# A change to a kernel

A Trainium2 kernel in Tile. Each change is traced through the code before it is run; then its result is given, and at the end why.

## The inputs

From the reference program:

~~~python
D_MODEL = 1024
BATCH = 1
SEQ = 2048
DEPTH = 2
N_A_LAYERS = DEPTH // 2
N_B_LAYERS = DEPTH - N_A_LAYERS
GLA_HEADS = 4
GLA_KEY_DIM = D_MODEL // 2
GLA_VAL_DIM = D_MODEL
GLA_HEAD_K = GLA_KEY_DIM // GLA_HEADS
GLA_HEAD_V = GLA_VAL_DIM // GLA_HEADS
GLA_GATE_RANK = 16
GLA_GATE_NORMALIZER = 16.0
GLA_CHUNK = 64
GLA_SPLITS = [GLA_KEY_DIM, 2 * GLA_KEY_DIM, 2 * GLA_KEY_DIM + GLA_VAL_DIM, 2 * GLA_KEY_DIM + 2 * GLA_VAL_DIM]
GLA_IN_DIM = 2 * GLA_KEY_DIM + 2 * GLA_VAL_DIM + GLA_GATE_RANK
SB_HEADS = 16
SB_HEAD_DIM = D_MODEL // SB_HEADS
SB_WIDTH = SB_HEADS * SB_HEAD_DIM
SB_QBLOCK = 128
RMS_EPS = 1e-6
kernel_name = 'yoco_gla_stickbreaking_adaln'
_first_inputs = setup_inputs
_narrow_inputs = setup_inputs
~~~

The reference program's inputs, by name, type and shape:

~~~text
x: float32 [1, 2048, 1024]
c: float32 [1, 1024]
norm_gain: float32 [2, 1024]
w_ada: float32 [2, 1024, 3072]
b_ada: float32 [2, 3072]
gla_w_in: float32 [1, 1024, 3088]
gla_w_gk2: float32 [1, 16, 512]
gla_b_gk: float32 [1, 512]
gla_o_gain: float32 [1, 256]
gla_w_out: float32 [1, 1024, 1024]
kv_gain: float32 [1024]
kv_w_ada: float32 [1024, 2048]
kv_b_ada: float32 [2048]
w_kv: float32 [1024, 2048]
sb_w_in: float32 [1, 1024, 2048]
sb_w_out: float32 [1, 1024, 1024]
final_gain: float32 [1024]
~~~

## The kernel

This version passes the check below.

~~~python
from contextlib import ExitStack, nullcontext
import numpy as np
import concourse.bass as bass
import concourse.tile as tile
from concourse import mybir
from concourse._compat import with_exitstack
F32 = mybir.dt.float32
F32R = mybir.dt.float32r
AF = mybir.ActivationFunctionType
ALU = mybir.AluOpType
PSUM = bass.MemoryType.PSUM
DRAM = bass.MemoryType.DRAM
P = 128
D = 1024
KT = D // P
SEQ = 2048
TG = 512
NG = SEQ // TG
GH = 4
GV = 256
SBP = 8
EPS = 1e-6
GAINS = (("norm_gain", 16), ("kv_gain", 8), ("final_gain", 8), ("o_gain", 2))
VECS = GAINS + (("c", 8), ("b_ada", 48), ("kv_b_ada", 16), ("b_gk", 4))
GN = 16.0
QS = 128.0 ** -0.5
SCALE_B = 64.0 ** -0.5
@with_exitstack
def yoco_kernel(ctx: ExitStack, tc: tile.TileContext, I: dict, O: dict):
    nc = tc.nc
    cpool = ctx.enter_context(tc.tile_pool(name="cpool", bufs=1))
    act = ctx.enter_context(tc.tile_pool(name="act", bufs=12))
    wraw = ctx.enter_context(tc.tile_pool(name="wraw", bufs=3))
    wsp = ctx.enter_context(tc.tile_pool(name="wsp", bufs=10))
    m4 = ctx.enter_context(tc.tile_pool(name="m4", bufs=14))
    m2 = ctx.enter_context(tc.tile_pool(name="m2", bufs=22))
    pl = ctx.enter_context(tc.tile_pool(name="pl", bufs=4, space=PSUM))
    pz = ctx.enter_context(tc.tile_pool(name="pz", bufs=2, space=PSUM))
    pw = ctx.enter_context(tc.tile_pool(name="pw", bufs=2, space=PSUM))
    po = pl
    dram = ctx.enter_context(tc.tile_pool(name="dram", bufs=1, space=DRAM))
    def t2(name, dt=F32):
        return m2.tile([P, TG], dt, tag="m2", name=name)
    def t4(name, shape, dt=F32):
        return m4.tile(shape, dt, tag="m4", name=name)
    def tact(name):
        return act.tile([P, 2, TG], F32R, tag="act", name=name)
    def bank(pool, name):
        return pool.tile([P, 512], F32, tag=pool.name, name=name)
    PE, ACT, DVE = mybir.EngineType.PE, mybir.EngineType.Activation, mybir.EngineType.DVE
    ctx.enter_context(tc.manual_schedule(engines={PE}))
    ident = cpool.tile([P, P], F32, tag="ident", name="ident")
    nc.gpsimd.memset(ident, 1.0)
    nc.gpsimd.affine_select(ident, ident, pattern=[[-1, P]], compare_op=ALU.is_equal,
                            fill=0.0, base=0, channel_multiplier=1)
    mean_d = cpool.tile([P, P], F32, tag="mean_d", name="mean_d")
    nc.vector.memset(mean_d, 1.0 / D)
    mean_v = cpool.tile([P, P], F32, tag="mean_v", name="mean_v")
    nc.vector.memset(mean_v, 1.0 / GV)
    ones = cpool.tile([P, 1], F32, tag="ones", name="ones")
    nc.vector.memset(ones, 1.0)
    epsc = cpool.tile([P, 1], F32, tag="epsc", name="epsc")
    nc.vector.memset(epsc, EPS)
    vecs = cpool.tile([P, sum(n for _, n in VECS)], F32, tag="vecs", name="vecs")
    nc.sync.dma_start(vecs, I["vecs"])
    off, V = 0, {}
    for name, n in VECS:
        V[name] = vecs[:, off:off + n]
        off += n
    gains = vecs[:, 0:sum(n for _, n in GAINS)]
    nc.vector.tensor_scalar(gains, gains, -0.5, None, op0=ALU.mult)
    c_col, b_ada, norm_gain = V["c"], V["b_ada"], V["norm_gain"]
    kv_b_ada, kv_gain, final_gain = V["kv_b_ada"], V["kv_gain"], V["final_gain"]
    b_gk, o_gain = V["b_gk"], V["o_gain"]
    s_col = cpool.tile([P, KT], F32, tag="s_col", name="s_col")
    nc.scalar.activation(s_col, c_col, AF.Sigmoid)
    nc.vector.tensor_tensor(s_col, s_col, c_col, op=ALU.mult)
    mods = {}
    def load_half(name, src, hf):
        raw = wraw.tile([P, 4, 256], F32, tag="wraw", name=f"wr_{name}_{hf}")
        nc.sync.dma_start(raw, src[:, 4 * hf:4 * hf + 4, :])
        hi = wsp.tile([P, 4, 256], F32R, tag="wsp", name=f"wh_{name}_{hf}")
        lo = wsp.tile([P, 4, 256], F32R, tag="wsp", name=f"wl_{name}_{hf}")
        return raw, hi, lo
    def load_split(name, src):
        out = []
        for hf in range(2):
            raw, hi, lo = load_half(name, src, hf)
            nc.scalar.activation(hi, raw, AF.Copy)
            nc.vector.tensor_tensor(lo, raw, hi.bitcast(F32), op=ALU.subtract)
            out += [(hi[:, j], lo[:, j]) for j in range(4)]
        return out
    def load_scaled(name, src, out, a):
        for hf in range(2):
            raw, hi, lo = load_half(name, src, hf)
            out += [(hi[:, j], lo[:, j]) for j in range(4)]
            for j in range(4):
                kt = 4 * hf + j
                s = a[:, kt:kt + 1]
                with relaxed(100):
                    nc.scalar.activation(hi[:, j], raw[:, j], AF.Copy, scale=s)
                    nc.vector.scalar_tensor_tensor(lo[:, j], raw[:, j], s, hi[:, j].bitcast(F32),
                                                 op0=ALU.mult, op1=ALU.subtract)
                yield
    def mm3(out, w, blk, x, order=range(KT), first=True, last=True):
        end = len(order) - 1
        for i, kt in enumerate(order):
            hi, lo = w[kt]
            hi = hi[:, blk * P:(blk + 1) * P]
            lo = lo[:, blk * P:(blk + 1) * P]
            nc.tensor.matmul(out, hi, x[kt][0], start=first and i == 0, stop=False)
            nc.tensor.matmul(out, hi, x[kt][1], start=False, stop=False)
            nc.tensor.matmul(out, lo, x[kt][0], start=False, stop=last and i == end)
            yield
    def urgent():
        return tc.high_priority(offset=1000)
    def relaxed(n):
        return tc.high_priority(offset=-n) if n else nullcontext()
    def result(gen):
        while True:
            try:
                next(gen)
            except StopIteration as e:
                return e.value
    def run(gen):
        for _ in gen:
            pass
    def chain(*gens):
        for x in gens:
            yield from x
    def pause(n):
        for _ in range(n):
            yield
    def weave(main, *sides):
        for i, _ in enumerate(main):
            for gen, start, every in sides:
                if i >= start and (i - start) % every == 0:
                    next(gen, None)
    class Sumsq:
        def __init__(self, name, n=TG, later=0):
            self.name, self.n, self.acc = name, n, t2(f"ss_{name}")[:, 0:n]
            self.count, self.later = 0, later
        def add(self, x):
            i, self.count = self.count, self.count + 1
            with relaxed(self.later):
                if i == 0:
                    nc.scalar.activation(self.acc, x, AF.Square)
                else:
                    s = t2(f"sq_{self.name}_{i}")[:, 0:self.n]
                    nc.scalar.activation(s, x, AF.Square)
                    nc.vector.tensor_tensor(self.acc, self.acc, s, op=ALU.add)
    def sumsq_steps(name, xs, later=0):
        ss = Sumsq(name, later=later)
        for x in xs:
            ss.add(x)
            yield
        return ss.acc
    def rstd(name, sq, mean, n=TG):
        ms = bank(po, f"ms_{name}")[:, 0:n]
        sq = sq if isinstance(sq, list) else [sq]
        for i, x in enumerate(sq):
            nc.tensor.matmul(ms, mean, x, start=i == 0, stop=i == len(sq) - 1)
        r = t2(f"r_{name}")[:, 0:n]
        q = t2(f"rq_{name}")[:, 0:n]
        nc.scalar.activation(r, ms, AF.Ln, bias=epsc)
        nc.scalar.activation(r, r, AF.Exp, scale=-0.5)
        nc.scalar.activation(q, r, AF.Square)
        nc.vector.scalar_tensor_tensor(q, ms, epsc, q, op0=ALU.add, op1=ALU.mult)
        nc.vector.scalar_tensor_tensor(r, q, -3.0, r, op0=ALU.add, op1=ALU.mult)
        return r
    def split(hi, lo, src):
        nc.scalar.activation(hi, src, AF.Copy)
        nc.vector.tensor_tensor(lo, src, hi.bitcast(F32), op=ALU.subtract)
        return hi, lo
    def ada_rows(name, w, j, pool):
        acc = t4(f"aa_{name}_{j}", [P, D])
        for kt in range(KT):
            raw = pool.tile([P, D], F32, tag=pool.name, name=f"wa_{name}_{j}_{kt}")
            nc.sync.dma_start(raw, w[kt * P:(kt + 1) * P, j * D:(j + 1) * D])
            s = s_col[:, kt:kt + 1]
            if kt == 0:
                nc.vector.tensor_scalar(acc, raw, s, None, op0=ALU.mult)
            else:
                nc.vector.scalar_tensor_tensor(acc, raw, s, acc, op0=ALU.mult, op1=ALU.add)
            yield
        return acc
    def ada_sum(pc, acc):
        for f in range(8):
            nc.tensor.matmul(pc[:, f:f + 1], acc[:, f * P:(f + 1) * P], ones, start=True, stop=True)
    def new_cond(name, n):
        mods[name] = cpool.tile([P, 8 * n], F32, tag=f"cond_{name}", name=f"cond_{name}")
        return mods[name]
    def ada(name, w, b, j0, n):
        cond = new_cond(name, n)
        for j in range(n):
            acc = yield from ada_rows(name, w, j0 + j, wraw)
            for _ in range(3):
                yield
            pc = bank(po, f"pc_{name}_{j}")
            ada_sum(pc, acc)
            nc.vector.tensor_tensor(cond[:, 8 * j:8 * j + 8], pc[:, 0:8],
                                    b[:, 8 * (j0 + j):8 * (j0 + j) + 8], op=ALU.add)
            yield
    def modulation(name, gain, cond):
        a = cpool.tile([P, KT], F32, tag=f"a_{name}", name=f"a_{name}")
        nc.vector.scalar_tensor_tensor(a, cond[:, 8:16], 1.0, gain, op0=ALU.add, op1=ALU.mult)
        return a, cond[:, 0:8]
    x1_d = [dram.tile([P, KT, TG], F32, tag=f"x1_{g}", name=f"x1_{g}") for g in range(NG)]
    xn_d = [dram.tile([P, KT, 2, TG], F32, tag=f"xn_{g}", name=f"xn_{g}") for g in range(NG)]
    og_d = [dram.tile([P, SBP, TG], F32, tag=f"og_{g}", name=f"og_{g}") for g in range(NG)]
    def load_x(g, i, name="x"):
        t = t4(f"{name}_{g}_{i}", [P, 2, TG])
        nc.sync.dma_start(t, I["x"][g][:, 2 * i:2 * i + 2, :])
        return [t[:, 0], t[:, 1]]
    def normed_in(T):
        r = rstd(f"x{T.g}", T.ss, mean_d)
        yield
        yield
        for i in range(4):
            xs = load_x(T.g, i, "xx")
            for j in range(2):
                modulate(T, 2 * i + j, xs[j], r)
                yield
    def new_h(g, kt):
        name = f"h_{g}_{kt}"
        return tact(name) if kt < 4 else t4(name, [P, 2, TG], F32R)
    def modulate(T, kt, src, r):
        a, b = mods["l0m"]
        h = new_h(T.g, kt)
        xn = t2(f"xn_{T.g}_{kt}")
        nc.vector.tensor_tensor(xn, src, r, op=ALU.mult)
        nc.scalar.activation(xn, xn, AF.Identity, bias=b[:, kt:kt + 1], scale=a[:, kt:kt + 1])
        T.hs.append(split(h[:, 0], h[:, 1], xn))
    def start():
        T = start_group(0)
        w = I["w_ada"][0]
        rows = [ada_rows("l0", w, j, act) for j in range(2)]
        xs, sq = [], []
        for i in range(4):
            xs += load_x(0, i)
            for kt in (2 * i, 2 * i + 1):
                sq.append(t2(f"sq_x0_{kt}"))
                nc.scalar.activation(sq[kt], xs[kt], AF.Square)
        for _ in range(6):
            next(rows[0])
        r = rstd("x0", sq, mean_d)
        cond, pcs = new_cond("l0", 2), []
        for j in range(2):
            acc = result(rows[j])
            if j:
                gate_weights()
                ahead.append(next(blocks))
            pcs.append(bank(po, f"pc_l0_{j}"))
            ada_sum(pcs[j], acc)
        for j in range(2):
            cols = slice(8 * j, 8 * j + 8)
            nc.vector.tensor_tensor(cond[:, cols], pcs[j][:, 0:8], b_ada[:, cols], op=ALU.add)
        a, b = mods["l0m"] = modulation("l0", norm_gain[:, 0:8], cond)
        def scaled(kt):
            h = new_h(0, kt)
            xn = t2(f"xn_0_{kt}")
            nc.vector.scalar_tensor_tensor(xn, xs[kt], a[:, kt:kt + 1], r, op0=ALU.mult, op1=ALU.mult)
            nc.scalar.activation(h[:, 0], xn, AF.Identity, bias=b[:, kt:kt + 1])
            return h, xn
        ready = [scaled(0)]
        for kt in range(KT):
            if kt + 1 < KT:
                ready.append(scaled(kt + 1))
            h, xn = ready[kt]
            nc.vector.scalar_tensor_tensor(h[:, 1], xn, b[:, kt:kt + 1], h[:, 0].bitcast(F32),
                                           op0=ALU.add, op1=ALU.subtract)
            T.hs.append((h[:, 0], h[:, 1]))
        return T
    masks = cpool.tile([P, 2, TG], mybir.dt.bfloat16, tag="masks", name="masks")
    nc.gpsimd.memset(masks, 1.0)
    nc.gpsimd.memset(masks[:, 0].rearrange("p (c t) -> p c t", t=64)[:, :, 0:1], 0.0)
    nc.gpsimd.memset(masks[:, 1].rearrange("p (c t) -> p c t", t=128)[:, :, 0:1], 0.0)
    states = [t4(f"state{i}", [P, GH, GV]) for i in range(2)]
    nc.gpsimd.memset(states[0], 0.0)
    lrw = cpool.tile([P, KT, 32], F32R, tag="lrw", name="lrw")
    gk2 = cpool.tile([96, 512], F32R, tag="gk2", name="gk2")
    def gate_weights():
        raw = m2.tile([P, KT, 16], F32, tag="m2", name="lrw_raw")
        nc.sync.dma_start(raw, I["w_lr"])
        raw2 = m2.tile([96, 512], F32, tag="m2", name="gk2_raw")
        nc.sync.dma_start(raw2, I["w_gk2"])
        with urgent():
            nc.scalar.activation(lrw[:, :, 0:16], raw, AF.Copy)
            nc.vector.tensor_tensor(lrw[:, :, 16:32], raw, lrw[:, :, 0:16].bitcast(F32), op=ALU.subtract)
            nc.scalar.activation(gk2, raw2, AF.Copy)
            nc.vector.tensor_tensor(gk2[64:96], raw2[64:96], gk2[64:96].bitcast(F32), op=ALU.subtract)
    def gate_low_rank(T):
        pr = bank(po, f"plr_{T.g}")
        for kt in range(KT):
            nc.tensor.matmul(pr[0:32], lrw[:, kt], T.hs[kt][0], start=kt == 0, stop=False)
            nc.tensor.matmul(pr[0:32], lrw[:, kt], T.hs[kt][1], start=False, stop=kt == KT - 1)
            yield
        T.lr = t2(f"lr_{T.g}", F32R)
        with urgent():
            hi, lo, again = T.lr[0:32], T.lr[32:64], T.lr[64:96]
            nc.scalar.activation(hi, pr[0:32], AF.Copy)
            nc.scalar.activation(again, pr[0:32], AF.Copy)
            nc.vector.tensor_tensor(lo, pr[0:32], hi.bitcast(F32), op=ALU.subtract)
    def gate(T, h):
        n = f"{T.g}_{h}"
        u = bank(po, f"u_{n}")
        nc.tensor.matmul(u, gk2[:, h * P:(h + 1) * P], T.lr[0:96], start=True, stop=True)
        bg = b_gk[:, h:h + 1]
        gk = t2(f"gk_{n}")
        e = t2(f"e_{n}")
        nc.vector.tensor_scalar(gk, u, bg, 0.0, op0=ALU.add, op1=ALU.min)
        nc.scalar.activation(e, u, AF.Abs, bias=bg)
        nc.scalar.activation(e, e, AF.Exp, scale=-1.0)
        nc.scalar.activation(e, e, AF.Ln, bias=1.0)
        nc.vector.tensor_tensor(gk, gk, e, op=ALU.subtract)
        b64 = e
        b128 = t2(f"b128_{n}")
        b64c = b64.rearrange("p (c t) -> p c t", t=64)
        b128c = b128.rearrange("p (c t) -> p c t", t=128)
        nc.vector.tensor_tensor_scan(b64, masks[:, 0], gk, 0.0, ALU.mult, ALU.add)
        nc.vector.tensor_tensor_scan(b128, masks[:, 1], gk, 0.0, ALU.mult, ALU.add)
        bl = m2.tile([P, 8], F32, tag="bl", name=f"bl_{n}", bufs=2)
        nc.vector.tensor_scalar(bl[:, 0:4], b128c[:, :, 127], 1.0 / GN, None, op0=ALU.mult)
        nc.vector.tensor_scalar(bl[:, 4:8], b64c[:, 0::2, 63], 1.0 / GN, None, op0=ALU.mult)
        G = Piece()
        G.ke, G.kf, G.kn, G.qe, G.qf = gk, t2(f"kf_{n}"), t2(f"kn_{n}"), b64, b128
        nc.scalar.activation(G.ke, b64, AF.Exp, scale=-1.0 / GN)
        for s in range(4):
            nc.scalar.activation(G.kf[:, s * P:(s + 1) * P], b128[:, s * P:(s + 1) * P], AF.Exp,
                                 bias=bl[:, s:s + 1], scale=-1.0 / GN)
            nc.scalar.activation(G.kn[:, s * 64:(s + 1) * 64], b64c[:, 2 * s, :], AF.Exp,
                                 bias=bl[:, 4 + s:5 + s], scale=-1.0 / GN)
        nc.scalar.activation(G.qe, b64, AF.Exp, scale=1.0 / GN)
        nc.scalar.activation(G.qf, b128, AF.Exp, scale=1.0 / GN)
        G.dec = m2.tile([P, 4], F32, tag="dec", name=f"dec_{n}", bufs=3)
        nc.scalar.activation(G.dec, bl[:, 0:4], AF.Exp)
        T.G[h] = G
    def qkv(T, h):
        n = f"{T.g}_{h}"
        wv = next_weight()
        v = t4(f"v_{n}", [P, 4, GV])
        for half in range(2):
            pv = bank(pl, f"pv_{n}_{half}")
            steps = [(kt, s) for s in range(2) for kt in range(KT)]
            if T.g == h == half == 0:
                steps.sort()
            for i, (kt, s) in enumerate(steps):
                o = pv[:, s * GV:(s + 1) * GV]
                hi, lo = wv[kt]
                t0 = (2 * half + s) * P
                xh, xl = T.hs[kt][0][:, t0:t0 + P], T.hs[kt][1][:, t0:t0 + P]
                nc.tensor.matmul(o, xh, hi, start=i == 0, stop=False)
                nc.tensor.matmul(o, xh, lo, start=False, stop=False)
                nc.tensor.matmul(o, xl, hi, start=False, stop=i == len(steps) - 1)
                if i % 2:
                    yield
            with urgent():
                nc.scalar.activation(v[:, 2 * half:2 * half + 2], pv, AF.Copy)
        wkq = next_weight()
        G = T.G[h]
        G.v = v
        pk = bank(pl, f"pk_{n}")
        yield from mm3(pk, wkq, 0, T.hs)
        with urgent():
            nc.vector.tensor_tensor(G.ke, pk, G.ke, op=ALU.mult)
            kn = G.kn[:, 0:256].rearrange("p (c t) -> p c t", t=64)
            nc.vector.tensor_tensor(kn, pk.rearrange("p (c t) -> p c t", t=64)[:, 0::2, :], kn, op=ALU.mult)
            nc.vector.tensor_tensor(G.kf, pk, G.kf, op=ALU.mult)
        pq = bank(pl, f"pq_{n}")
        yield from mm3(pq, wkq, 1, T.hs)
        with urgent():
            nc.vector.scalar_tensor_tensor(G.qe, pq, QS, G.qe, op0=ALU.mult, op1=ALU.mult)
            nc.vector.scalar_tensor_tensor(G.qf, pq, QS, G.qf, op0=ALU.mult, op1=ALU.mult)
    def gla(T, h):
        n = f"{T.g}_{h}"
        G = T.G.pop(h)
        psc = bank(pw, f"psc_{n}")
        for s in range(4):
            c0 = s * P
            nc.tensor.matmul(psc[:, c0:c0 + P], G.ke[:, c0:c0 + P], G.qe[:, c0:c0 + P], start=True, stop=True)
            nc.tensor.matmul(psc[0:64, c0 + 64:c0 + P], G.kn[:, s * 64:(s + 1) * 64],
                             G.qe[:, c0 + 64:c0 + P], start=True, stop=True)
            yield
        sc = t2(f"sc_{n}")
        with urgent():
            nc.scalar.activation(sc, psc, AF.Copy)
        sc3 = sc.rearrange("p (c t) -> p c t", t=P)
        nc.gpsimd.affine_select(sc3, sc3, pattern=[[0, 4], [1, P]], compare_op=ALU.is_ge,
                                fill=0.0, base=0, channel_multiplier=-1)
        pkt = bank(pw, f"pkt_{n}")
        for s in range(4):
            nc.tensor.transpose(pkt[:, s * P:(s + 1) * P], G.kf[:, s * P:(s + 1) * P], ident)
        kft = t2(f"kft_{n}")
        with urgent():
            nc.vector.tensor_copy(kft, pkt)
        for _ in range(6):
            yield
        pos = [bank(pz, f"po_{n}_{v2}") for v2 in range(2)]
        old, new = states[T.g % 2][:, h], states[(T.g + 1) % 2][:, h]
        part = t4(f"st_{n}", [P, 3, GV])
        st = [old] + [part[:, i] for i in range(3)] + [new]
        for s in range(4):
            cols = slice(s * P, (s + 1) * P)
            for v2 in range(2):
                nc.tensor.matmul(pos[v2][:, cols], G.v[:, s, v2 * P:(v2 + 1) * P], sc[:, cols],
                                 start=s == 0, stop=False)
            if s % 2 == 0:
                pst = bank(pw, f"pst_{n}_{s}")
            inc = [pst[:, i * GV:(i + 1) * GV] for i in range(2)]
            nc.tensor.matmul(inc[s % 2], kft[:, cols], G.v[:, s], start=True, stop=True)
            if s % 2:
                with urgent():
                    for i in range(2):
                        j = s - 1 + i
                        nc.vector.scalar_tensor_tensor(st[j + 1], st[j], G.dec[:, j:j + 1], inc[i],
                                                       op0=ALU.mult, op1=ALU.add)
            yield
        for _ in range(8):
            yield
        for s in range(4):
            cols = slice(s * P, (s + 1) * P)
            for v2 in range(2):
                nc.tensor.matmul(pos[v2][:, cols], st[s][:, v2 * P:(v2 + 1) * P], G.qf[:, cols],
                                 start=False, stop=s == 3)
            yield
        with urgent():
            ss = result(sumsq_steps(f"o{n}", pos))
        for _ in range(5):
            yield
        r = rstd(f"o{n}", ss, mean_v)
        on = t4(f"on_{n}", [P, 2, TG])
        for v2 in range(2):
            nc.vector.scalar_tensor_tensor(on[:, v2], pos[v2], o_gain[:, v2:v2 + 1], r,
                                           op0=ALU.mult, op1=ALU.mult)
        T.on[h] = on
        yield
    def out_gate(T, h):
        n = f"{T.g}_{h}"
        wg = next_weight()
        for v2 in range(2):
            pg = bank(pl, f"pg_{n}_{v2}")
            yield from mm3(pg, wg, v2, T.hs)
            sg = t2(f"sg_{n}_{v2}")
            nc.scalar.activation(sg, pg, AF.Sigmoid)
            nc.vector.tensor_tensor(sg, pg, sg, op=ALU.mult)
            T.sg[h, v2] = sg
    def gated(T, h):
        on = T.on.pop(h)
        for v2 in range(2):
            sg = T.sg.pop((h, v2))
            nc.vector.tensor_tensor(sg, on[:, v2], sg, op=ALU.mult)
            og = tact(f"og_{T.g}_{h}_{v2}")
            T.og.append(split(og[:, 0], og[:, 1], sg))
    def out_proj(T):
        g = T.g
        gt = mods["g0"]
        T.x1 = []
        for fp in range(4):
            w = next_weight()
            x1 = t4(f"x1_{g}_{fp}", [P, 2, TG])
            nc.sync.dma_start(x1, I["x"][g][:, 2 * fp:2 * fp + 2, :])
            py = [bank(pl, f"py_{g}_{2 * fp + j}") for j in range(2)]
            for hf in range(2) if fp == 0 else ():
                for j in range(2):
                    yield from mm3(py[j], w, j, T.og, range(4 * hf, 4 * hf + 4), hf == 0, hf == 1)
            for j in range(2):
                f = 2 * fp + j
                if fp:
                    yield from mm3(py[j], w, j, T.og)
                with relaxed(100):
                    nc.vector.scalar_tensor_tensor(x1[:, j], py[j], gt[:, f:f + 1], x1[:, j],
                                                 op0=ALU.mult, op1=ALU.add)
                T.x1.append(x1[:, j])
            nc.sync.dma_start(x1_d[g][:, 2 * fp:2 * fp + 2, :], x1)
    def normed_out(T):
        g = T.g
        ss = yield from sumsq_steps(f"y{g}", T.x1, 100)
        for _ in range(10):
            yield
        r = rstd(f"y{g}", ss, mean_d)
        for f in range(KT):
            nc.vector.tensor_tensor(T.x1[f], T.x1[f], r, op=ALU.mult)
            xn = tact(f"x1n_{g}_{f}")
            split(xn[:, 0], xn[:, 1], T.x1[f])
            nc.sync.dma_start(xn_d[g][:, f], xn.bitcast(F32))
            yield
    class Piece:
        pass
    def start_group(g):
        T = Piece()
        T.g, T.hs, T.G, T.on, T.sg, T.og = g, [], {}, {}, {}, []
        return T
    def squares_in(T):
        T.ss = yield from sumsq_steps(f"x{T.g}", (x for i in range(4) for x in load_x(T.g, i)))
    def call(f, *a):
        f(*a)
        yield
    def weight_blocks():
        for g in range(NG):
            seq = [("v", 0), ("kq", 0), ("v", 1), ("kq", 1), ("v", 2), ("kq", 2), ("g", 0),
                   ("v", 3), ("kq", 3), ("g", 1), ("g", 2), ("g", 3)] + [("out0", i) for i in range(4)]
            for kind, i in seq:
                yield load_split(f"{kind}{g}_{i}", I["w_" + kind][i])
    blocks = weight_blocks()
    ahead = []
    def next_weight():
        if not ahead:
            ahead.append(next(blocks))
        w = ahead.pop()
        n = next(blocks, None)
        if n is not None:
            ahead.append(n)
        return w
    sides = []
    def spawn(gen, delay=0, every=1):
        sides.append([gen, delay, every])
        return gen
    def play(main):
        for _ in main:
            for f in list(sides):
                if f[1] > 0:
                    f[1] -= 1
                else:
                    f[1] = f[2] - 1
                    try:
                        next(f[0])
                    except StopIteration:
                        sides.remove(f)
    def heads(T):
        for h in range(GH):
            while T.ready <= h:
                yield
            yield from gla(T, h)
    def gates(T):
        for h in range(GH):
            while h not in T.on or (h, 1) not in T.sg:
                yield
            gated(T, h)
            yield
    def is_ready(T):
        T.ready += 1
        yield
    biases = cpool.tile([P, 4 * SBP], F32, tag="biases", name="biases")
    def bias_sums(i):
        which, m = (("w_kv", "kvm"), ("w_qg", "l1m"))[i]
        b = mods[m][1]
        def total(p, acc):
            pb = bank(po, f"pb_{i}_{p}")[:, 0:2 * P]
            for j in range(2):
                nc.tensor.transpose(pb[:, j * P:(j + 1) * P], acc[:, j * P:(j + 1) * P], ident)
            at = 4 * p + 2 * i
            nc.vector.tensor_reduce(biases[:, at:at + 2], pb.rearrange("p (j t) -> p j t", j=2),
                                    axis=mybir.AxisListType.X, op=ALU.add)
        def load(p, hf):
            raw = wsp.tile([P, 4, 256], F32R, tag="wsp", name=f"wb_{i}_{p}_{hf}").bitcast(F32)
            nc.sync.dma_start(raw, I[which][p][:, 4 * hf:4 * hf + 4, :])
            return raw
        seq = [(p, hf) for p in range(SBP) for hf in range(2)]
        raw, before = load(*seq[0]), None
        for n, (p, hf) in enumerate(seq):
            yield
            if hf == 0:
                acc = t2(f"bs_{i}_{p}")[:, 0:2 * P]
            with relaxed(200):
                for j in range(4):
                    kt = 4 * hf + j
                    s = b[:, kt:kt + 1]
                    if kt == 0:
                        nc.vector.tensor_scalar(acc, raw[:, j], s, None, op0=ALU.mult)
                    else:
                        nc.vector.scalar_tensor_tensor(acc, raw[:, j], s, acc, op0=ALU.mult, op1=ALU.add)
            if hf == 0 and before:
                total(*before)
            before = p, acc
            if n + 1 < len(seq):
                raw = load(*seq[n + 1])
        yield
        total(*before)
    def layer0():
        with tc.manual_schedule(engines={PE, ACT, DVE, mybir.EngineType.SP}):
            T = start()
        after = iter(())
        slow = ada("g0", I["w_ada"][0], b_ada, 2, 1)
        for g in range(NG):
            T.ready = 0
            first = qkv(T, 0)
            for _ in gate_low_rank(T):
                if g == 0:
                    next(first)
            spawn(slow, 1, 9)
            spawn(call(gate, T, 0), 3)
            spawn(after, 10, 2)
            extra = spawn(bias_sums(g - 2), 10, 12) if g > 1 else iter(())
            mix, gat = spawn(heads(T)), spawn(gates(T))
            N = start_group(g + 1) if g + 1 < NG else None
            for h, g_h in ((0, ()), (1, ()), (2, (0,)), (3, (1, 2, 3))):
                if h + 1 < GH:
                    spawn(call(gate, T, h + 1), 14)
                yield from first if h == 0 else qkv(T, h)
                spawn(is_ready(T), 6)
                for i in g_h:
                    if i == 2 and N:
                        spawn(squares_in(N), 8, 1)
                    yield from out_gate(T, i)
            run(mix)
            run(gat)
            into = normed_in(N) if N else prepare_pair(0)
            spawn(into, 2, 4 if N else 3)
            yield from out_proj(T)
            run(into)
            run(slow)
            run(extra)
            after = normed_out(T)
            if g == 0:
                slow = ada("kv", I["kv_w_ada"], kv_b_ada, 0, 2)
            if g == 1:
                mods["kvm"] = modulation("kv", kv_gain, mods["kv"])
                slow = ada("l1", I["w_ada"][1], b_ada[:, 24:48], 0, 3)
            if g == 2:
                mods["l1m"] = modulation("l1", norm_gain[:, 8:16], mods["l1"])
                mods["g1"] = mods["l1"][:, 16:24]
            T = N
        last.append(after)
    A, B = slice(0, 64), slice(64, 128)
    def new_weights(p):
        W = Piece()
        W.w = {}
        return W
    def pair_weights(p, W, i):
        which, m = (("w_kv", "kvm"), ("w_qg", "l1m"))[i]
        W.w[which] = []
        return load_scaled(f"{which}{p}", I[which][p], W.w[which], mods[m][0])
    def pair_bias(p, i):
        at = 4 * p + 2 * i
        return biases[:, at:at + 1], biases[:, at + 1:at + 2]
    LIN_STEPS = 4 * KT + 1
    def pair_linear(p, g, W, Ls):
        L = Piece()
        prev = Ls[g - 1] if g else None
        Ls.append(L)
        xs = []
        for kt in range(KT):
            x = tact(f"xb_{p}_{g}_{kt}")
            nc.sync.dma_start(x.bitcast(F32), xn_d[g][:, kt])
            xs.append((x[:, 0], x[:, 1]))
        n = f"{p}_{g}"
        pv = bank(pl, f"lv_{n}")
        yield from mm3(pv, W.w["w_kv"], 1, xs)
        bk, bv = pair_bias(p, 0)
        vt = t2(f"vt_{n}")
        nc.scalar.activation(vt, pv, AF.Identity, bias=bv)
        L.last = m2.tile([P, 1], F32, tag="vlast", name=f"vl_{n}", bufs=2)
        nc.gpsimd.tensor_copy(L.last, vt[:, TG - 1:TG])
        dv = t2(f"dv_{n}")
        nc.vector.tensor_tensor(dv[:, 1:], vt[:, 0:TG - 1], vt[:, 1:], op=ALU.subtract)
        if prev is None:
            nc.gpsimd.tensor_scalar(dv[:, 0:1], vt[:, 0:1], -1.0, None, op0=ALU.mult)
        else:
            nc.gpsimd.tensor_tensor(dv[:, 0:1], prev.last, vt[:, 0:1], op=ALU.subtract)
        pk = bank(pl, f"lk_{n}")
        yield from mm3(pk, W.w["w_kv"], 0, xs)
        L.k = t4(f"k_{n}", [P, 2, TG], F32R)
        nc.scalar.activation(L.k[A, 0], pk[A], AF.Identity, bias=bk[A])
        nc.scalar.activation(L.k[B, 1], pk[B], AF.Identity, bias=bk[B])
        nc.vector.scalar_tensor_tensor(L.k[B, 0], pk[A], bk[A], L.k[A, 0].bitcast(F32),
                                       op0=ALU.add, op1=ALU.subtract)
        nc.vector.scalar_tensor_tensor(L.k[A, 1], pk[B], bk[B], L.k[B, 1].bitcast(F32),
                                       op0=ALU.add, op1=ALU.subtract)
        pq = bank(pl, f"lq_{n}")
        yield from mm3(pq, W.w["w_qg"], 0, xs)
        bq, bgt = pair_bias(p, 1)
        L.q = t4(f"q_{n}", [P, 2, TG], F32R)
        L.ql = [t2(f"ql{h}_{n}", F32R) for h in range(2)]
        nc.scalar.activation(L.q[A, 0], pq[A], AF.Identity, bias=bq[A])
        nc.scalar.activation(L.q[B, 1], pq[B], AF.Identity, bias=bq[B])
        nc.vector.scalar_tensor_tensor(L.ql[0][A], pq[A], bq[A], L.q[A, 0].bitcast(F32),
                                       op0=ALU.add, op1=ALU.subtract)
        nc.vector.scalar_tensor_tensor(L.ql[1][B], pq[B], bq[B], L.q[B, 1].bitcast(F32),
                                       op0=ALU.add, op1=ALU.subtract)
        for x in (L.q[:, 0], L.q[:, 1]), L.ql:
            nc.sync.dma_start(x[0][B].bitcast(F32), x[0][A].bitcast(F32))
            nc.sync.dma_start(x[1][A].bitcast(F32), x[1][B].bitcast(F32))
        pg = bank(pl, f"lg_{n}")
        for i, _ in enumerate(mm3(pg, W.w["w_qg"], 1, xs)):
            yield
            if i == 5:
                pd = bank(pl, f"pd_{n}")
                for s in range(4):
                    nc.tensor.transpose(pd[:, s * P:(s + 1) * P], dv[:, s * P:(s + 1) * P], ident)
                L.v = t4(f"v2_{n}", [P, 4, 2, 2, 64], F32R)
                pd4 = pd.rearrange("p (s h d) -> p s h d", s=4, h=2)
                nc.scalar.activation(L.v[:, :, :, 0], pd4, AF.Copy)
                nc.vector.tensor_tensor(L.v[:, :, :, 1], pd4, L.v[:, :, :, 0].bitcast(F32), op=ALU.subtract)
        L.g = t2(f"g_{n}")
        nc.scalar.activation(L.g, pg, AF.Sigmoid, bias=bgt)
        nc.vector.scalar_tensor_tensor(L.g, pg, bgt, L.g, op0=ALU.add, op1=ALU.mult)
    class Unit:
        def __init__(self, p, g, h, c, Ls, before):
            self.p, self.g, self.h, self.c = p, g, h, c
            self.Ls, self.before = Ls, before
            self.diag = c == g
            self.n = f"{p}_{g}_{h}_{c}"
            self.S, self.split = [], []
        def scores(self, tb):
            L, h, diag = self.Ls[self.g], self.h, self.diag
            k = self.Ls[self.c].k
            w = (tb + 1) * P if diag else TG
            tcol = slice(tb * P, (tb + 1) * P)
            z = bank(pz, f"z_{self.n}_{tb}")[:, 0:w]
            nc.tensor.matmul(z, L.q[:, h, tcol], k[:, h, 0:w], start=True, stop=False)
            nc.tensor.matmul(z, L.ql[h][:, tcol], k[:, h, 0:w], start=False, stop=True)
            s_ = t2(f"S_{self.n}_{tb}")
            s = s_[:, 0:w]
            nc.scalar.activation(s, z, AF.Sigmoid, scale=-SCALE_B)
            if diag:
                nc.gpsimd.affine_select(s[:, w - P:], s[:, w - P:], pattern=[[-1, P]],
                                        compare_op=ALU.is_gt, fill=1.0, base=0, channel_multiplier=1)
            nc.vector.tensor_tensor_scan(s[:, ::-1], s[:, ::-1], s[:, ::-1],
                                       1.0 if diag else self.before.S[tb][:, 0:1], ALU.mult, ALU.min)
            self.S.append(s_)
        def turn(self, sb):
            t0 = sb if self.diag else 0
            pt = bank(pw, f"pt_{self.n}_{sb}")
            for tb in range(t0, 4):
                nc.tensor.transpose(pt[:, tb * P:(tb + 1) * P], self.S[tb][:, sb * P:(sb + 1) * P], ident)
            hi = t2(f"sh_{self.n}_{sb}", F32R)[:, t0 * P:]
            lo = t2(f"sl_{self.n}_{sb}", F32R)[:, t0 * P:]
            nc.scalar.activation(hi, pt[:, t0 * P:], AF.Copy, bias=-1.0)
            nc.vector.scalar_tensor_tensor(lo, pt[:, t0 * P:], -1.0, hi.bitcast(F32),
                                           op0=ALU.add, op1=ALU.subtract)
            self.split.append((hi, lo))
        def values(self, sb):
            if self.diag and sb == 0:
                self.o = bank(po, f"o_{self.n}")
            elif sb == 0:
                self.o = self.before.o
            t0 = sb if self.diag else 0
            o = self.o[:, t0 * P:]
            v = self.Ls[self.c].v[:, sb, self.h].rearrange("p a d -> p (a d)")
            hi, lo = self.split[sb]
            nc.tensor.matmul(o, v, hi, start=self.diag and sb == 0, stop=False)
            nc.tensor.matmul(o, v, lo, start=False, stop=self.c == 0 and sb == 3)
            if self.c == 0 and sb == 3:
                self.finish()
        def finish(self):
            p, g, h = self.p, self.g, self.h
            L = self.Ls[g]
            mine = slice(64 * h, 64 * h + 64)
            other = slice(64 - 64 * h, 128 - 64 * h)
            if h == 0:
                L.o = t2(f"oB_{p}_{g}")
            tmp = t2(f"ot_{p}_{g}_{h}")
            nc.scalar.activation(tmp[mine], self.o[other], AF.Copy)
            nc.vector.tensor_tensor(L.o[mine], self.o[mine], tmp[mine], op=ALU.add)
            if h == 1:
                nc.vector.tensor_tensor(L.o, L.o, L.g, op=ALU.mult)
                if p < SBP - 1:
                    nc.sync.dma_start(og_d[g][:, p], L.o)
                else:
                    last_ogs[g][p] = split(t2(f"ogh_{g}", F32R), t2(f"ogl_{g}", F32R), L.o)
    FINAL_STEPS = 8 * KT
    last_ogs = {g: {} for g in range(NG)}
    def final_inputs(g):
        for i in range(SBP - 1):
            name = f"ogs_{g}_{i}"
            og = tact(name) if g % 2 == 0 or i < 5 else t4(name, [P, 2, TG], F32R)
            raw = og[:, 1].bitcast(F32)
            nc.sync.dma_start(raw, og_d[g][:, i, :])
            with relaxed(50):
                last_ogs[g][i] = split(og[:, 0], og[:, 1], raw)
            yield
    def final(g, t0=0, n=TG):
        gt = mods["g1"]
        cols = slice(t0, t0 + n)
        ogs = [tuple(x[:, cols] for x in last_ogs[g][i]) for i in range(SBP)]
        name = f"{g}_{t0}"
        x2s = []
        ss = Sumsq(f"f{name}", n)
        ahead = [load_split(f"f{name}_0", I["w_out1"][0])]
        for fp in range(4):
            w = ahead.pop()
            if fp < 3:
                ahead.append(load_split(f"f{name}_{fp + 1}", I["w_out1"][fp + 1]))
            x2 = t4(f"x2_{name}_{fp}", [P, 2, TG])[:, :, 0:n]
            nc.sync.dma_start(x2, x1_d[g][:, 2 * fp:2 * fp + 2, cols])
            pys = [bank(pl, f"pf_{name}_{2 * fp + j}")[:, 0:n] for j in range(2)]
            for hf in range(2):
                for j in range(2):
                    yield from mm3(pys[j], w, j, ogs, range(4 * hf, 4 * hf + 4), hf == 0, hf == 1)
            for j in range(2):
                f = 2 * fp + j
                with relaxed(100):
                    nc.vector.scalar_tensor_tensor(x2[:, j], pys[j], gt[:, f:f + 1], x2[:, j],
                                                   op0=ALU.mult, op1=ALU.add)
                x2s.append(x2[:, j])
                ss.add(x2[:, j])
        r = rstd(f"f{name}", ss.acc, mean_d, n)
        for f in range(KT):
            with relaxed(400):
                nc.vector.scalar_tensor_tensor(x2s[f], x2s[f], final_gain[:, f:f + 1], r,
                                               op0=ALU.mult, op1=ALU.mult)
            nc.sync.dma_start(O["y"][g][:, f, cols], x2s[f])
    LAG_T, LAG_V = 5, 2
    AHEAD = (0.1, 0.0, 0.15, 0.6)
    Ws = {}
    def prepare_pair(p):
        Ws[p] = new_weights(p)
        for i in range(2):
            yield from pair_weights(p, Ws[p], i)
    def layer1(after):
        Ls = {p: [] for p in range(SBP)}
        weave(pair_linear(0, 0, Ws[0], Ls[0]), (after, 0, 2))
        turns, values = [], []
        def final_all():
            seq = [final(g) for g in range(NG - 1)]
            seq += [final(NG - 1, i * TG // 2, TG // 2) for i in range(2)]
            for i, gen in enumerate(seq):
                ahead = final_inputs(i + 1) if i + 1 < NG else iter(())
                if i == 0:
                    yield from final_inputs(0)
                for j in range(FINAL_STEPS):
                    next(gen)
                    if i and j == (8 if i < 4 else 14):
                        run(seq[i - 1])
                    if j >= 32 and j % 4 == 0:
                        next(ahead, None)
                    yield
                run(ahead)
            run(seq[-1])
        finals = final_all()
        def step(gens, at):
            for f in gens:
                gen, n, f0, f1 = f[:4]
                want = min(n, int(n * (at - f0) / (f1 - f0) + 1e-6))
                while f[4] < want:
                    next(gen, None)
                    f[4] += 1
        def projections():
            for p in range(SBP):
                for g in range(NG):
                    side, start, every = iter(()), 0, 2
                    if g == 0:
                        if p == 0:
                            continue
                        side = pair_weights(p, Ws[p], 1)
                    elif g == NG - 1 and p + 1 < SBP:
                        Ws[p + 1] = new_weights(p + 1)
                        side, start = pair_weights(p + 1, Ws[p + 1], 0), LIN_STEPS // 2
                    for i, _ in enumerate(pair_linear(p, g, Ws[p], Ls[p])):
                        if i >= start and (i - start) % every == 0:
                            next(side, None)
                        yield
                    run(side)
                    yield
        stream = projections()
        made = [0]
        def project(n):
            while made[0] < n and next(stream, 0) is None:
                made[0] += 1
        for p in range(SBP):
            for g in range(NG):
                units = []
                for h in range(2):
                    before = None
                    for c in range(g, -1, -1):
                        before = Unit(p, g, h, c, Ls[p], before)
                        units.append(before)
                fill = [[after, 26, 0, 1, 0]] if p == 0 and g < 2 else []
                if p == SBP - 1 and g + 1 == NG:
                    fill.append([finals, FINAL_STEPS + SBP - 1, 0, 1.0, 0])
                n0, n1 = made[0], int(LIN_STEPS * (NG * p + g + 1 + AHEAD[g]))
                steps = [(u, j) for u in units for j in range(4)]
                def go(at):
                    step(fill, at)
                    project(n0 + int(at * (n1 - n0) + 1e-6))
                for i, (u, j) in enumerate(steps):
                    u.scores(j)
                    turns.append((u, j))
                    go((i + 0.7) / len(steps))
                    if len(values) > LAG_V:
                        v = values.pop(0)
                        v[0].values(v[1])
                    go((i + 1) / len(steps))
                    if len(turns) > LAG_T:
                        t = turns.pop(0)
                        t[0].turn(t[1])
                        values.append(t)
                project(LIN_STEPS * (NG * p + g + 1))
                for f in fill:
                    if f[0] is not finals and (f[0] is not after or g):
                        run(f[0])
        while turns or values:
            for _ in range(3):
                next(finals)
            if turns:
                t = turns.pop(0)
                t[0].turn(t[1])
                values.append(t)
            for _ in range(3):
                next(finals)
            if len(values) > (LAG_V if turns else 0):
                v = values.pop(0)
                v[0].values(v[1])
        run(finals)
    last = []
    play(layer0())
    layer1(last[0])
def _col(a):
    a = np.asarray(a).reshape(-1)
    return np.ascontiguousarray(a.reshape(-1, P).T)
def _blocks(w, n):
    w = np.asarray(w)
    return np.ascontiguousarray(w.reshape(KT, P, w.shape[1] // n, n).transpose(2, 1, 0, 3))
def _pair(a, b, n=P):
    return np.ascontiguousarray(np.concatenate([_blocks(a, n), _blocks(b, n)], axis=3))
def layout(inp):
    inp = {k: np.asarray(v) for k, v in inp.items()}
    wi = inp["gla_w_in"][0]
    kd = 512
    return {
        "x": np.ascontiguousarray(inp["x"][0].reshape(NG, TG, KT, P).transpose(0, 3, 2, 1)),
        "vecs": np.concatenate([_col(inp[{"b_gk": "gla_b_gk", "o_gain": "gla_o_gain"}.get(name, name)])
                                for name, _ in VECS], axis=1),
        "w_ada": inp["w_ada"],
        "kv_w_ada": inp["kv_w_ada"],
        "w_kq": _pair(wi[:, kd:2 * kd], wi[:, 0:kd]),
        "w_v": _blocks(wi[:, 2 * kd:2 * kd + D], 256),
        "w_g": _blocks(wi[:, 2 * kd + D:2 * kd + 2 * D], 256),
        "w_lr": _blocks(wi[:, 2 * kd + 2 * D:], 16)[0],
        "w_gk2": np.tile(inp["gla_w_gk2"][0], (6, 1)),
        "w_out0": _blocks(inp["gla_w_out"][0], 256),
        "w_kv": _pair(inp["w_kv"][:, :D], inp["w_kv"][:, D:]),
        "w_qg": _pair(inp["sb_w_in"][0][:, :D], inp["sb_w_in"][0][:, D:]),
        "w_out1": _blocks(inp["sb_w_out"][0], 256),
    }
def kernel(**inputs):
    import concourse.bacc as _bacc
    from concourse.bass_utils import run_bass_kernel_spmd as _run
    nc = _bacc.Bacc("TRN2", target_bir_lowering=False, num_devices=1)
    arrays, I = {}, {}
    for name, a in layout(inputs).items():
        arrays[f"in_{name}_dram"] = a = np.ascontiguousarray(a)
        I[name] = nc.dram_tensor(f"in_{name}_dram", a.shape, mybir.dt.from_np(a.dtype), kind="ExternalInput").ap()
    O = {"y": nc.dram_tensor("out_y_dram", (NG, P, KT, TG), F32, kind="ExternalOutput").ap()}
    with tile.TileContext(nc) as tc:
        yoco_kernel(tc, I, O)
    r = _run(nc, [arrays], core_ids=[0])
    y = r.results[0]["out_y_dram"]
    return np.ascontiguousarray(y.transpose(0, 3, 2, 1).reshape(1, SEQ, D))
~~~

## The check

Each version is built for the chip and then run in the instruction-level simulator with its race detector on. The run must end, and the outputs must be finite and agree with the reference within bounds. A version can fail by a data race, a semaphore race, a deadlock, NaN or inf, wrong values, a read of memory that it has not written, or a refusal by the build. The simulator fills memory that was never written with NaN and refuses most reads of bytes that still belong to an earlier tile. Tile gives a tile its slot at its first write; tiles of one tag take their slots in the order in which the code first writes them, while other ready work may be reordered; a deadlock over slots is found when the kernel is built.

## Change 1, to the kernel above

~~~diff
--- before.py
+++ after.py
@@ -590,7 +590,7 @@
             spawn(slow, 1, 9)
             spawn(call(gate, T, 0), 3)
             spawn(after, 10, 2)
-            extra = spawn(bias_sums(g - 2), 10, 12) if g > 1 else iter(())
+            extra = spawn(bias_sums(g - 2), 60, 11) if g > 1 else iter(())
             mix, gat = spawn(heads(T)), spawn(gates(T))
             N = start_group(g + 1) if g + 1 < NG else None
             for h, g_h in ((0, ()), (1, ()), (2, (0,)), (3, (1, 2, 3))):
~~~

### Trace

1. The diff has one hunk, in `layer0`: `spawn(bias_sums(g - 2), 10, 12)` becomes `spawn(bias_sums(g - 2), 60, 11)`, for g = 2 and 3. It moves the place in the code of the `wsp` raws, the `m2` accumulators, the `pl` banks `pb_…`, the PE transposes and the writes to `biases`. Shapes and indices stay the same.

2. Tick arithmetic. `play` calls a side once its count is 0, then sets it to `every - 1`. The old calls fall at ticks 11, 23, …; call k is at 11+12(k-1). The new call k is at 61+11(k-1). `bias_sums` has 16 yields in its loop and one after it, so 18 calls. Call k (2 to 16) consumes raw k-2 and loads raw k-1. Call 17 consumes raw 15, and call 18 runs `total(7)`.

3. Main ticks of group 3. `qkv` yields 8+8+8+8 = 32, four times 128. `out_gate` yields 16, four times 64. So `out_proj` starts after tick 192 and yields 64 more, to tick 256. Old: the last load is at tick 191 and `total` at 215. New: loads 12 to 15 are at 193, 204, 215 and 226, the last consumption at 237, and `total(7)` at 248. Does any part fall outside the group? No: 248 < 256, and `run(extra)` would finish it anyway. Values in `biases` are complete before layer 1.

4. Are the modulation vectors present? `mods["kvm"]` is set after g = 1 and `mods["l1m"]` after g = 2, both before the spawns that read them. That closes.

5. Group 2: does the late stream meet slot pressure in `wsp` (bufs=10)? Two live weight blocks take 4 tiles each, 8 in all. `normed_in` takes `act`, `m4` and `m2`, no `wsp`. One raw is loaded after the previous one's readers are issued, so 8+1 or 8+2 fits. No cycle in `wsp` here.

6. Group 3: what else takes `wsp` during `out_proj`? `into = prepare_pair(0)` is spawned with delay 2, every 3: calls at 195, 198, …. `load_scaled` takes two tiles per half: kv half 0 at 195, kv half 1 at 207 (call 5), qg half 0 at 219 (call 9), qg half 1 at 231 (call 13). These tiles are read by `pair_linear` in layer 1, so no PE instruction of `out_proj` frees them.

7. Weight blocks: `next_weight` pops one and loads the next. fp = 0 (after 192) loads out0_1, fp = 1 (after 208) loads out0_2, fp = 2 (after 224) loads out0_3, and fp = 3 (after 240) loads none.

8. Order of first writes on the tag from 207: kv half 1 (207), out0_2 (after 208), raw 14 (215), qg half 0 (219), out0_3 (after 224), raw 15 (226), qg half 1 (231). When raw 15 wants its slot, kv holds 4, qg half 0 holds 2 and out0_3 holds 4: 10 of 10, even with out0_2 and raw 14 already released. Raw 15 can only take a slot that out0_3 frees.

9. Does out0_3 free one in time? fp = 3 runs `mm3(py[0])` over ticks 241 to 248 and `mm3(py[1])` over 249 to 256. `py[1]` reads hi and lo of both halves, so all four tiles live past tick 248. PE is under `tc.manual_schedule(engines={PE})`, so its order is the code's.

10. Side call 18 at tick 248 issues `nc.tensor.transpose(pb[...], acc[...], ident)` for pair 7, before the matmuls of `py[1]`. That `acc` includes kt 4 to 7 from raw 15: `scalar_tensor_tensor(acc, raw[:, j], s, acc, ...)`. The cycle: transpose waits on acc, acc on raw 15, raw 15 on a slot of out0_3, out0_3 on `py[1]` matmuls, which are behind the transpose on PE.

11. Could the cycle be escaped? Using a different slot fails, since the other six are held for layer 1. Writing raw 15 ahead of out0_3 fails, since tiles of one tag are first written in code order. `relaxed(200)` changes only priority. In the old version raw 15 came at 191, before any persistent tile, and only qg half 1 waited for out0_3, with no PE instruction of `out_proj` behind it.

12. Weighing: no wrong values or races appear, as the same dependencies are tracked by Tile. The `wsp` cycle is met on every schedule and should be found when the kernel is built. The forecast is a deadlock over slots in group 3.

Verdict before the run: it deadlocks (chance of passing: 4 in 100).

### Result

The version deadlocked.

~~~text
DeadlockException: Deadlock detected!
Tile xb_0_0_4_8110 (needed by I-8111, InstDMACopy from kernel.py::644) is waiting for a slot of tag 'act' of pool 'act' (bufs=12); all of that tag's slots are held by og_3_0_0_7188, og_3_0_1_7192, og_3_1_0_7550, og_3_1_1_7554, og_3_2_0_7661, og_3_2_1_7665, og_3_3_0_7749, og_3_3_1_7753, xb_0_0_0_8102, xb_0_0_1_8104, xb_0_0_2_8106, xb_0_0_3_8108.
Tile wb_1_7_1_7978 (needed by I-7979, InstDMACopy from kernel.py::556) is waiting for a slot of tag 'wsp' of pool 'wsp' (bufs=10); all of that tag's slots are held by wh_out03_3_0_7947, wh_out03_3_1_7953, wh_w_kv0_0_7789, wh_w_kv0_1_7848, wh_w_qg0_0_7922, wl_out03_3_0_7948, wl_out03_3_1_7954, wl_w_kv0_0_7790, wl_w_kv0_1_7849, wl_w_qg0_0_7923.
Tile wr_w_qg1_0_9609 (needed by I-9610, InstDMACopy from kernel.py::81) is waiting for a slot of tag 'wraw' of pool 'wraw' (bufs=3); all of that tag's slots are held by wr_w_kv1_0_9299, wr_w_kv1_1_9444, wr_w_qg0_1_7997.
If the tiles on a line above must be live at the same time, raise bufs= for their tag or give some of them another tag.
  line 945, in kernel: with tile.TileContext(nc) as tc:
~~~

## Trying a fix

Steps 8 to 10 found it. `wb_1_7_1_7978` is their raw 15; its ten `wsp` holders are four out0_3, four kv and two qg tiles. `xb_0_0_4_8110` and `wr_w_qg1_0_9609` wait downstream. Keeping delay 60, a shorter period must load raw 15 earlier.

~~~diff
--- before.py
+++ after.py
@@ -591,5 +591,5 @@
             spawn(call(gate, T, 0), 3)
             spawn(after, 10, 2)
-            extra = spawn(bias_sums(g - 2), 60, 11) if g > 1 else iter(())
+            extra = spawn(bias_sums(g - 2), 60, 9) if g > 1 else iter(())
             mix, gat = spawn(heads(T)), spawn(gates(T))
             N = start_group(g + 1) if g + 1 < NG else None
~~~

Call k now falls at 61+9(k-1): raw 15 at 196, `total(7)` at 214. Before raw 15 come out0_1 and kv half 0, so it needs at most a slot of out0_0 half 0, whose last matmul is at tick 200, ahead of the transpose. Remaining tiles of `prepare_pair` and out0_3 follow it. The denser stream shifts `pl` and `m2` demand among the gates in groups 2 and 3; still one accumulator, briefly two. A pass is likely. Chance of passing: 90 in 100.

The patched version passed the check.

The run confirms that period 9 removes the slot deadlock; the patched version was not run on a chip. It cures the fault for the check by moving the last load and the last transposes earlier, with no added dependency. The late start at tick 61 stays. Given up is the spacing of 11 ticks: the stream now ends at tick 214 instead of 248, and group 2 gets the shorter period too. No other printed place needs mending.

## Why change 1 failed

The deciding rule is the check's: tiles of one tag are first written in code order. With it goes the fixed PE order, which comes from `tc.manual_schedule(engines={PE})` in the kernel. The release of the slot that a tile waits for may therefore not depend on matmuls that stand on PE behind an instruction needing that tile's data. Before the change the old period and delay protected these lines: the last raw came before any tile kept for layer 1.

On a chip. The build stops while the instructions are being ordered, so no program exists and nothing reaches a chip.

The trace in hindsight. Steps 8 to 10 decided it, and the cycle they give is the true one.

The failed build bears out step 11's answer that the cycle could not be escaped. The patched version passed, so no second fault showed in it.

To carry over. When a delay or period of a side generator changes, recompute the tick of its last tile load and its last PE instruction. Then compare them with tiles of the same tag that later phases keep, and with the in-order PE work that must free the remaining slots.
